# A change to a kernel

A Trainium2 kernel in raw Bass. Each change is traced through the code before it is run; then its result is given, and at the end why.

## The inputs

From the reference program:

~~~python
D_MODEL = 1024
BATCH = 1
SEQ = 256
DEPTH = 1
DEC_BATCH = 8
DEC_SEQ = 8
PAST_LEN = 2048
PAGE_SIZE = 128
LRU_WIDTH = D_MODEL
LRU_HEADS = 16
LRU_BLOCK = LRU_WIDTH // LRU_HEADS
LRU_C = 8.0
CONV_A_WIDTH = 4
SC_WIDTH = D_MODEL
CONV_B_WIDTH = 3
IN_WIDTH = 2 * LRU_WIDTH + 3 * SC_WIDTH + 2 * D_MODEL
N_EXPERTS = 32
TOP_K = 4
D_FF = D_MODEL
SWIGLU_LIMIT = 7.0
SWIGLU_ALPHA = 1.702
MOE_BLOCK = 128
LN_EPS = 1e-5
DEEPNORM_ALPHA = (2.0 * DEPTH) ** 0.25
DEEPNORM_BETA = (8.0 * DEPTH) ** -0.25
kernel_name = "hawk_shortconv_moe_deepnorm_step"
_drawn_inputs = setup_inputs
def setup_inputs(seed: int = 0) -> dict:
    key = jax.random.key(seed)
    ks = jax.random.split(key, 26)
    nrm = lambda k, shape, scale: scale * jax.random.normal(k, shape, jnp.float32)
    u = jax.random.uniform(ks[9], (DEPTH, LRU_WIDTH), jnp.float32, 0.9, 0.999)
    a0 = u ** (1.0 / LRU_C)
    lru_lambda = jnp.log(a0) - jnp.log1p(-a0)
    return {
        "x_prompt": nrm(ks[0], (BATCH, SEQ, D_MODEL), 1.0),
        "x_sample": nrm(ks[1], (DEC_BATCH, DEC_SEQ, D_MODEL), 1.0),
        "state_rglru_h": nrm(ks[2], (DEPTH, DEC_BATCH, LRU_WIDTH), 0.5),
        "state_rglru_conv": nrm(ks[3], (DEPTH, DEC_BATCH, CONV_A_WIDTH - 1, LRU_WIDTH), 1.0),
        "state_shortconv": nrm(ks[4], (DEPTH, DEC_BATCH, CONV_B_WIDTH - 1, SC_WIDTH), 1.0),
        "w_in": nrm(ks[5], (DEPTH, D_MODEL, IN_WIDTH), D_MODEL ** -0.5),
        "b_in": nrm(ks[6], (DEPTH, IN_WIDTH), 0.02),
        "conv_a_w": nrm(ks[7], (DEPTH, CONV_A_WIDTH, LRU_WIDTH), CONV_A_WIDTH ** -0.5),
        "conv_a_b": nrm(ks[8], (DEPTH, LRU_WIDTH), 0.02),
        "lru_wa": nrm(ks[10], (DEPTH, LRU_HEADS, LRU_BLOCK, LRU_BLOCK), LRU_BLOCK ** -0.5),
        "lru_ba": nrm(ks[11], (DEPTH, LRU_WIDTH), 0.02),
        "lru_wx": nrm(ks[12], (DEPTH, LRU_HEADS, LRU_BLOCK, LRU_BLOCK), LRU_BLOCK ** -0.5),
        "lru_bx": nrm(ks[13], (DEPTH, LRU_WIDTH), 0.02),
        "lru_lambda": lru_lambda,
        "conv_b_w": nrm(ks[14], (DEPTH, CONV_B_WIDTH, SC_WIDTH), CONV_B_WIDTH ** -0.5),
        "w_out": nrm(ks[15], (DEPTH, D_MODEL, D_MODEL), DEEPNORM_BETA * D_MODEL ** -0.5),
        "ln1_g": 1.0 + nrm(ks[16], (DEPTH, D_MODEL), 0.02),
        "ln1_b": nrm(ks[17], (DEPTH, D_MODEL), 0.02),
        "router_w": nrm(ks[18], (DEPTH, D_MODEL, N_EXPERTS), D_MODEL ** -0.5),
        "router_b": nrm(ks[19], (DEPTH, N_EXPERTS), 0.01),
        "w_gu": nrm(ks[20], (DEPTH, N_EXPERTS, D_MODEL, 2 * D_FF), D_MODEL ** -0.5),
        "b_gu": nrm(ks[21], (DEPTH, N_EXPERTS, 2 * D_FF), 0.02),
        "w_down": nrm(ks[22], (DEPTH, N_EXPERTS, D_FF, D_MODEL), DEEPNORM_BETA * D_FF ** -0.5),
        "b_down": nrm(ks[23], (DEPTH, N_EXPERTS, D_MODEL), 0.02),
        "ln2_g": 1.0 + nrm(ks[24], (DEPTH, D_MODEL), 0.02),
        "ln2_b": nrm(ks[25], (DEPTH, D_MODEL), 0.02),
    }
def setup_inputs(seed=0):
    import zlib
    import numpy as np
    out = dict(_drawn_inputs(seed))
    spreads = {}
    factors = {'lru_ba': 8.0,
     'lru_bx': 7.129,
     'router_b': 3.084,
     'b_gu': 8.0,
     'b_down': 6.379,
     'ln2_g': 2.85,
     'ln2_b': 2.807}
    for name, (base, spread) in spreads.items():
        noise = np.random.default_rng([zlib.crc32(name.encode()), seed]).standard_normal(out[name].shape)
        drawn = base * np.exp(spread * noise) if base else spread * noise
        out[name] = __import__('jax').numpy.asarray(drawn.astype(out[name].dtype))
    for name, factor in factors.items():
        out[name] = (out[name] * factor).astype(out[name].dtype)
    return out
~~~

## The kernel

This version passes the check below. Parts that the changes do not touch are left out, as marked.

~~~python
from contextlib import ExitStack
import concourse.bass as bass
from concourse import mybir
P = 128
D = 1024
KC = D // P
SEQ, DB, DS = 256, 8, 8
NS = DB * DS
T = SEQ + NS
TILES = [(0, P), (P, P), (2 * P, NS)]
IN_W = 7 * D
NP = 7 * KC
RING = 4
PB = 4
SLOTS, UNITS = 10, 6
WIDE = 4 * D
LOOP = 14
ALONE = (0, LOOP, LOOP + 2)
AHEAD = 3
NE, TOPK, FF = 32, 4, 1024
ROWS = 64
MAX_EXTRA = T * TOPK // ROWS
NB = (T + ROWS - 1) // ROWS
HALF = 512
ALPHA = 2.0 ** 0.25
EPS = 1e-5
LIMIT, SW_ALPHA = 7.0, 1.702
XA, GA, BG, CG, V, MA, MB = range(7)
ORDER = [XA, CG, V, GA, BG, MA, MB]
CAW, CAB, LBA, LBX, LAM, CBW, BIN = 0, 32, 40, 48, 56, 64, 88
NPRM = BIN + 7 * KC
ALU = mybir.AluOpType
ACT = mybir.ActivationFunctionType
AX_X = mybir.AxisListType.X
# ... lines 35 to 37 left out
U32 = mybir.dt.uint32
ds = bass.ds
XB, TB, CB = 2, 3, (4, 6, 4)
LAST_SUMS = ((1, 6), (0, 4), (2, 0))
T_ORDER = (2, 0, 1)
XT_BANK = {2: 5, 0: 0, 1: 2}
PREV, LIST = LOOP - 1, 24
class Chain:
    def __init__(self, eng, sem):
        self.eng, self.sem, self.n, self.off = eng, sem, 0, 0
    def __call__(self, ins):
        ins.then_inc(self.sem, 1)
        self.n += 1
        self.eng.wait_ge(self.sem, self.off + self.n)
def hybrid_layer(nc, x_prompt, x_sample, state_h, state_conv, state_sc, w_in, b_in, conv_a_w,
# ... lines 53 to 57 left out
    with ctx:
        def sb(name, shape, dt=F32):
            return ctx.enter_context(nc.sbuf_tensor(name, shape, dt))
        def sem(name):
            return ctx.enter_context(nc.semaphore(name))
        base = -(-nc.sbuf_base // 32) * 32
        size = (nc.sbuf_usable_end - base) // 32 * 32
        ctx.enter_context(nc.sbuf_tensor("arena", [P, size // 4], F32))
        slot = 4 * WIDE
        XT, X1 = SLOTS * slot, SLOTS * slot + 12 * D
        MID = X1 + 12 * D
        MID_SIZE = 10 * D
        at = [MID + MID_SIZE]
        def place(name, shape, offset, dt=F32):
            return nc.alloc_sbuf_tensor_at(name, shape, dt, offset=base + offset)
        def small_tile(name, shape, dt=F32):
            n = 4
            for d in shape[1:]:
                n *= d
            at[0] += -(-n // 32) * 32
            assert at[0] <= size, at[0] - size
            return place(name, shape, at[0] - -(-n // 32) * 32, dt)
# ... lines 80 to 86 left out
        def in_dsm(n):
            dat[0] += n
            assert dat[0] <= 2 * D
            return dsm[:, dat[0] - n:dat[0]]
# ... lines 91 to 109 left out
        xT = place("xT", [P, KC, T], MID)
# ... lines 111 to 113 left out
        posT4 = small_tile("posT4", [P, T], F32R)
        ident = small_tile("ident", [P, P])
        onehotT = small_tile("onehotT", [P, 2, T], F32R)
        upper = place("upper", [P, P], at[0] - 8 * T)
        ones = place("ones", [P, P], at[0] - 8 * T + 4 * P)
        rb = place("rb", [P, NE], at[0] - 8 * T + 8 * P)
        iota = small_tile("iota", [P, ROWS])[:, :]
        rw = small_tile("rw", [P, KC, NE])
        esel4 = place("esel4", [P, 2, 2, ROWS], at[0] - 4 * KC * NE, F32R)
        posm = small_tile("posm", [P, 3, NE])
        gate = small_tile("gate", [P, 3, NE])
        where4 = small_tile("where4", [P, 2, NE])
        row_at = small_tile("row_at", [P, NB + 1])
        shift = small_tile("shift", [P, NB + 1])[:, :]
        items = small_tile("items", [1, 2, LIST], I32)
# ... lines 129 to 131 left out
        small = small_tile("small", [P, 8])
        row_no = small_tile("row_no", [P, 1])
        PS = ctx.enter_context(nc.psum_tensor("PS", [P, 8, HALF], F32))
# ... lines 135 to 141 left out
        def halves(ap):
            return ap.rearrange("p (a n) -> p a n", a=2)
        def pr(t):
            return t[:, 0:SEQ]
        def sm(t):
            return t[:, SEQ:T].rearrange("p (b s) -> p b s", b=DB)
        mid = place("mid", [P, MID_SIZE // 4], MID)
        xg_sb, xgT_f = (mid[:, i * HALF:(i + 1) * HALF] for i in range(2))
        ys = place("ys", [P, 2, HALF], MID + 8 * HALF, F32R)
        def y_rows(a, low):
            first = ROWS * (a ^ low)
            return ys[first:first + ROWS, a, :]
# ... lines 154 to 161 left out
        pos4 = mid[:, 5 * HALF - 3 * P:5 * HALF].rearrange("p (t a h e) -> p t a h e", t=3, a=2, h=2)
        rat = [0]
        def route(n):
            rat[0] += n
            assert rat[0] <= D
            return x_tok[:, 2, rat[0] - n:rat[0]]
        lg = route(96).rearrange("p (t e) -> p t e", t=3)
        mask = route(96).rearrange("p (t e) -> p t e", t=3)
        cnt, ext, incl, excl = (route(32) for _ in range(4))
        top = route(24).rearrange("p (t k) -> p t k", t=3)
        idx = route(24).bitcast(U32).rearrange("p (t k) -> p t k", t=3)
        idf = route(24).rearrange("p (t k) -> p t k", t=3)
        ek = route(12).rearrange("p (t k) -> p t k", t=3)
        es = route(3)
        tab = route(64).rearrange("p (a e) -> p a e", a=2)
        hit, low = route(32), route(32)
        tabc = route(2)
        prf = route(12)
        oh4 = mid[:, 5 * HALF - 384:5 * HALF].rearrange("p (t k e) -> p t k e", t=3, k=TOPK)
        og4 = mid[:, 2 * HALF:2 * HALF + 384].rearrange("p (t k e) -> p t k e", t=3, k=TOPK)
        x_in = sem("x_in")
        prm_in, st_in, wab_in, misc_in, ln_in = (sem(n) for n in
                                                 ("prm_in", "st_in", "wab_in", "misc_in", "ln_in"))
        raw_in = [sem(f"raw_in{j}") for j in range(RING)]
        hi_ok, lo_ok = sem("hi_ok"), sem("lo_ok")
        wout_in = [sem(f"wout_in{j}") for j in range(4)]
# ... lines 188 to 190 left out
        const_ok, zero_ok, pool_own = sem("const_ok"), sem("zero_ok"), sem("pool_own")
# ... lines 192 to 199 left out
        wout_done, shifted = sem("wout_done"), sem("shifted")
        so_turned, so_ok = sem("so_turned"), sem("so_ok")
        var_ok, std_ok, x1_ok = sem("var_ok"), sem("std_ok"), sem("x1_ok")
        x1_turned, x1T_ok, lg_done, lg_taken = (sem(n) for n in ("x1_turned", "x1T_ok", "lg_done", "lg_taken"))
        top_ok, exp_ok = sem("top_ok"), sem("exp_ok")
        mask_ok, rank_done, gate_ok = sem("mask_ok"), sem("rank_done"), sem("gate_ok")
        pos_ok, pos_turned, posT_ok = sem("pos_ok"), sem("pos_turned"), sem("posT_ok")
        g4_ok, gate_turned, gT_ok = sem("g4_ok"), sem("gate_turned"), sem("gT_ok")
        tab_ok, tab_done, items_ok = sem("tab_ok"), sem("tab_done"), sem("items_ok")
        oh_ok = sem("oh_ok")
        xg_done, xg_ok, tx_done, xgT_ok = (sem(n) for n in ("xg_done", "xg_ok", "tx_done", "xgT_ok"))
        spread_done, ohT_ok = sem("spread_done"), sem("ohT_ok")
        used = sem("used")
# ... lines 213 to 217 left out
        dve_own, dve_end = sem("dve_own"), sem("dve_end")
# ... lines 219 to 223 left out
        def landed(n, it):
            twice = 2 if (n - UNITS * LOOP) % SLOTS < 2 else 1
            return it * (16 * twice) + 16 * (n // SLOTS + 1 + (n % SLOTS < 4))
        def rows_in(i):
            return i + 1 if i < LOOP + 2 else i + 2
        @block.sync
        def _(sp):
            def load_piece(q):
                if q >= RING:
                    sp.wait_ge(lo_ok, q - RING + 1)
                col = ORDER[q % 7] * D + (q // 7) * P
                sp.dma_start(raw[:, q % RING], win_v[:, :, col:col + P]).then_inc(raw_in[q % RING], 16)
            def rows_of_unit(n, e):
                u, e = n % UNITS, ds(n // UNITS, 1) if e is None else ds(e, 1)
                if u < 4:
                    return 2, w_gu[0, e, 2 * u * P:2 * (u + 1) * P, :].rearrange("a (p j) n -> p (a j) n", j=2)
                u -= 4
                return 4, w_down[0, e, 4 * u * P:4 * (u + 1) * P, :].rearrange("a (p j) n -> p (a j) n", j=4)
            def load_unit(n, e=None):
                k, src = rows_of_unit(n, e)
                sp.dma_start(ring[:, n % SLOTS, :].rearrange("p (j n) -> p j n", j=k), src)\
                  .then_inc(unit_in[n % SLOTS], 16)
            def load_half(n, j):
                sp.dma_start(ring[:, n, j * 2 * D:(j + 1) * 2 * D], rows_of_unit(n, None)[1][:, j, :])\
                  .then_inc(unit_in[n], 16)
            load_piece(0)
            sp.dma_start(x_tok[:, 0:2, :], x_prompt[0].rearrange("(t p) d -> p t d", p=P)).then_inc(x_in, 16)
            sp.dma_start(x_tok[0:NS, 2, :], x_sample.rearrange("b s d -> (b s) d")).then_inc(x_in, 16)
            load_piece(1)
            rows = 0
            for src, n in ((conv_a_w, 32), (conv_a_b, 8), (lru_ba, 8), (lru_bx, 8), (lru_lambda, 8), (conv_b_w, 24)):
                v = src[0] if n > 8 else src
                sp.dma_start(vrows[rows:rows + n, 0, :], v.rearrange("a (c p) -> (a c) p", p=P)).then_inc(prm_in, 16)
                rows += n
            sp.dma_start(vrows[0:7 * KC, 1, :], b_in.rearrange("a (c p) -> (a c) p", p=P)).then_inc(prm_in, 16)
# ... lines 259 to 268 left out
            for a in range(2):
                for h in range(2):
# ... lines 271 to 273 left out
                    sp.dma_start(bias_raw[rows, 2 * HALF:3 * HALF],
                                 b_down[0, :, a * HALF:(a + 1) * HALF]).then_inc(bias_in, 16)
            for q in range(4, NP):
                load_piece(q)
                if q % 4 == 3 and q < 7 + 4 * KC:
# ... lines 279 to 281 left out
                    load_half(k // 2, k % 2)
            sp.dma_start(rw[:, :, :], router_w[0].rearrange("(k p) e -> p k e", p=P)).then_inc(misc_in, 16)
            sp.dma_start(rb[:, :], router_b[0:1, :].to_broadcast([P, NE])).then_inc(misc_in, 16)
            sp.dma_start(ln_g, ln1_g[0:1, :].to_broadcast([P, D])).then_inc(ln_in, 16)
            for j in range(4):
                if j < 2:
# ... lines 288 to 292 left out
            load_unit(4)
            sp.dma_start(ln_b, ln1_b[0:1, :].to_broadcast([P, D])).then_inc(ln_in, 16)
            load_unit(6)
            sp.wait_ge(block_ok, KC + 1)
# ... lines 297 to 321 left out
            sp.wait_ge(used, n_more * (2 * UNITS) + (UNITS * NE - SLOTS + 1))
            sp.dma_start(ln2g, ln2_g[0:1, :].to_broadcast([P, D])).then_inc(ln2_in, 16)
            sp.dma_start(ln2b, ln2_b[0:1, :].to_broadcast([P, D])).then_inc(ln2_in, 16)
            for q, (t, _) in enumerate(LAST_SUMS):
                t0, n = TILES[t]
# ... lines 327 to 334 left out
        def _(pool):
            pool.memset(ident[:, :], 0.0).then_inc(pool_own, 1)
            pool.memset(upper[:, :], 1.0).then_inc(pool_own, 1)
            pool.memset(ones[:, :], 1.0).then_inc(const_ok, 1)
            pool.wait_ge(pool_own, 2)
            pool.affine_select(out=ident[:, :], in_=ident[:, :], compare_op=ALU.not_equal, fill=1.0,
                               base=0, pattern=[[-1, P]], channel_multiplier=1).then_inc(const_ok, 1)
            pool.affine_select(out=upper[:, :], in_=upper[:, :], compare_op=ALU.is_gt, fill=0.0,
                               base=0, pattern=[[1, P]], channel_multiplier=-1).then_inc(const_ok, 1)
            pool.memset(wab, 0.0).then_inc(zero_ok, 1)
            pool.iota(iota, pattern=[[1, ROWS]], base=0, channel_multiplier=0,
                      allow_small_or_imprecise_dtypes=True).then_inc(const_ok, 1)
            pool.iota(row_no[:, :], pattern=[[0, 1]], base=0, channel_multiplier=1,
                      allow_small_or_imprecise_dtypes=True).then_inc(const_ok, 1)
            for q, (t, _) in enumerate(LAST_SUMS[:2]):
                n = TILES[t][1]
                pool.wait_ge(scaled_ok, q + 1)
                pool.tensor_tensor(x1[0:n, t, :], x1[0:n, t, :], ln2g[0:n, :], ALU.mult).then_inc(pool_own, 1)
                pool.wait_ge(pool_own, q + 3)
                pool.tensor_tensor(x1[0:n, t, :], x1[0:n, t, :], ln2b[0:n, :], ALU.add).then_inc(out_ok, 1)
        @block.scalar
        def _(act):
            def split_high(q):
                act.wait_ge(raw_in[q % RING], 16 * (q // RING + 1))
                if q >= RING:
                    act.wait_ge(proj_done, q - RING + 1)
                act.activation(w_hi[:, q % RING], raw[:, q % RING], ACT.Copy).then_inc(hi_ok, 1)
# ... lines 362 to 410 left out
            def turned(q):
                t0, n = TILES[T_ORDER[q]]
                act.wait_ge(x1_turned, q + 1)
                b = XT_BANK[T_ORDER[q]]
                if n == P:
                    src = PS[:, b:b + 2, :].rearrange("p a (k m) -> p (a k) m", m=P)
                else:
                    src = PS[:, b, :].rearrange("p (k m) -> p k m", m=n)
                act.activation(xT[:, :, t0:t0 + n], src, ACT.Copy).then_inc(x1T_ok, 1)
            act.wait_ge(wout_done, 1)
            act.activation(x1[0:NS, 2, HALF:D], PS[64:64 + NS, 4, :], ACT.Copy).then_inc(shifted, 1)
            for q, t in enumerate(T_ORDER):
                n = TILES[t][1]
# ... lines 424 to 433 left out
            row = 0
            for dst, n in ((h_prompt[0], 1), (h_sample[0], 8), (conv_prompt[0, 0], 3),
                           (conv_sample[0].rearrange("b j d -> (b j) d"), 24), (sc_prompt[0, 0], 2),
                           (sc_sample[0].rearrange("b j d -> (b j) d"), 16)):
                act.dma_start(dst, so_rows[row:row + n, :]).then_inc(so_out, 16)
                row += n
            act.wait_ge(top_ok, 1)
            act.activation(ek, ek, ACT.Exp).then_inc(exp_ok, 1)
            def take_xg(count):
                act.wait_ge(xg_done, count)
                act.activation(xg_sb, PS[:, XB, :], ACT.Copy).then_inc(xg_ok, 1)
            def take_xgT(count):
                act.wait_ge(tx_done, count)
                act.activation(xgT_f, PS[:, TB, :], ACT.Copy).then_inc(xgT_ok, 1)
            take_xg(1)
            take_xgT(1)
# ... lines 450 to 488 left out
        def _(pe):
            mm = pe.matmul
            def keep_busy(n, bank):
                for _ in range(n):
                    mm(PS[:, bank, 0:P], ones[:, :], ones[:, :], start=True, stop=True)
            pe.wait_ge(const_ok, 1)
            keep_busy(24, 7)
            pe.wait_ge(const_ok, 5)
            pe.wait_ge(x_in, 32)
            for k in range(KC):
# ... lines 499 to 512 left out
            with pe.Fori(0, KC // PB) as g:
                for q in range(7 * PB):
# ... lines 515 to 524 left out
                    if j == 6:
# ... lines 526 to 528 left out
                        for a in range(2):
                            mm(PS[:, 6 + a, 0:T], wcur[:, a, :], xc, start=True, stop=True).then_inc(gates_done, 1)
            pe.wait_ge(proj_taken, KC + 7 * KC)
            def project(t, a, ks):
                t0, n = TILES[t]
                out = PS[64 * a:64 * a + n, 4, :] if t == 2 else PS[0:n, 2 * t + a, :]
                for k in ks:
                    last = mm(out, mixT[:, k, t0:t0 + n], slot_out[:, k // 2, k % 2, a * HALF:(a + 1) * HALF],
                              start=(k == 0), stop=(k == KC - 1))
                return last
# ... lines 539 to 551 left out
            def turn_x1(q):
                n = TILES[T_ORDER[q]][1]
                pe.wait_ge(x1_ok, q + 1)
                for k in range(KC):
                    b = XT_BANK[T_ORDER[q]] + (k * n) // HALF
                    o = (k * n) % HALF
                    last = pe.transpose(PS[:, b, o:o + n], x1[0:n, T_ORDER[q], k * P:(k + 1) * P], ident[0:n, 0:n])
                last.then_inc(x1_turned, 1)
            def logits(q):
                t = T_ORDER[q]
                t0, n = TILES[t]
                pe.wait_ge(x1T_ok, q + 1)
                for k in range(KC):
                    last = mm(PS[0:n, 4, t * NE:(t + 1) * NE], xT[:, k, t0:t0 + n], rw[:, k, :],
                              start=(k == 0), stop=(k == KC - 1))
                return last
            pe.wait_ge(misc_in, 32)
            turn_x1(0)
            turn_x1(1)
            pe.wait_ge(gates_taken, 2 + 2 * KC)
            for k in range(KC):
                last = pe.transpose(PS[0:54, 6 + k // 4, (k % 4) * P:(k % 4 + 1) * P], so[:, k, :], ident[:, :])
            last.then_inc(so_turned, 1)
            logits(0)
            logits(1)
            keep_busy(3, 1)
            turn_x1(2)
            keep_busy(2, 1)
            logits(2).then_inc(lg_done, 1)
            keep_busy(12, 1)
            pe.wait_ge(mask_ok, 1)
            for t in range(4):
                terms = [(ones, u) for u in range(min(t, 3))] + ([(upper, t)] if t < 3 else [])
                for q, (m, u) in enumerate(terms):
                    last = mm(PS[:, 5, t * NE:(t + 1) * NE], m[:, :], mask[:, u, :],
                              start=(q == 0), stop=(q == len(terms) - 1))
            last.then_inc(rank_done, 1)
            pe.wait_ge(so_ok, 1)
            def gather(count):
                pe.wait_ge(oh_ok, count)
                for t, (t0, n) in enumerate(TILES):
                    for a in range(2):
                        last = mm(PS[64 * a:64 * a + 64, XB, :], onehot[0:n, t, :],
                                  x1[0:n, t, a * HALF:(a + 1) * HALF], start=(t == 0), stop=(t == 2))
                last.then_inc(xg_done, 1)
            def turn_x(src, done):
                for v in range(2):
                    for j in range(2):
                        last = pe.transpose(PS[:, TB, (2 * v + j) * P:(2 * v + j + 1) * P],
                                            src[:, 2 * P * v + j:2 * P * (v + 1):2], ident[:, :])
                last.then_inc(done, 1)
            def turn_h(src, done):
                for j in range(4):
                    last = pe.transpose(PS[:, TB, j * P:(j + 1) * P], src[:, j:HALF:4], ident[:, :])
                last.then_inc(done, 1)
            def combine(t, par, bank):
                t0, n = TILES[t]
                for a in range(2):
                    last = mm(PS[0:n, bank + a, :], onehotT[:, par, t0:t0 + n], ys[:, a, :], start=True, stop=True)
                last.then_inc(c_done, 1)
            keep_busy(6, 1)
            gather(1)
            pe.wait_ge(g4_ok, 1)
            for t, (t0, n) in enumerate(TILES):
                last = pe.transpose(PS[:, 7, t0:t0 + n], gate4[0:n, t], ident[0:n, 0:n])
            last.then_inc(gate_turned, 1)
            pe.wait_ge(tab_ok, 1)
# ... lines 619 to 628 left out
            def unit(n, it):
                pe.wait_ge(unit_in[n % SLOTS], landed(n, it))
                return ring[:, n % SLOTS, :]
            def chosen(par):
                return esel4[:, par].rearrange("p a r -> p (a r)")
            def add_bias(par):
                for b in range(2):
                    mm(PS[:, b, :], chosen(par), bias4[:, b, :], start=True, stop=False)
            def gated_bias(t, bank):
                t0, n = TILES[t]
                for a in range(2):
                    rows = slice(64 * a, 64 * a + 64)
                    mm(PS[0:n, bank + a, :], gT_hi[rows, t0:t0 + n], bias4[rows, 2, :], start=True, stop=False)
                    last = mm(PS[0:n, bank + a, :], gT_lo[rows, t0:t0 + n], bias4[rows, 2, :], start=False, stop=True)
                last.then_inc(c_done, 1)
            def one_expert(i, it):
                s, n = i % 2, UNITS * i
                def sum_up(t):
                    if i == 0:
                        gated_bias(t, CB[t])
                    else:
                        combine(t, 1 - s, CB[t])
                pe.wait_ge(xgT_ok, 2 * it + rows_in(i))
                if i in ALONE:
                    add_bias(s)
                for u in range(4):
                    w = unit(n + u, it)
                    for j in range(2):
                        for b in range(2):
                            for a in range(2):
                                o = 2 * D * j + (2 * b + a) * HALF
                                last = mm(PS[64 * a:64 * a + 64, b, :], xgT[:, 2 * (u % 2) + j, u // 2, :],
                                          w[:, o:o + HALF], start=False, stop=(u == 3 and j == 1))
                    last.then_inc(used, 1)
                if i == 0:
                    pe.wait_ge(posT_ok, 1)
                mm(PS[:, TB, 0:T], chosen(s), posT4[:, :], start=True, stop=True).then_inc(spread_done, 1)
                if i > 0:
                    pe.wait_ge(ylo_ok, 2 * it + i)
# ... lines 668 to 679 left out
                if i + 1 < NE:
                    if i + 1 not in ALONE:
                        add_bias(1 - s)
                    pe.wait_ge(xg_ok, 2 * it + (rows_in(i) + 1))
                    pe.wait_ge(hT_ok, 2 * it + (i + 1))
                    turn_x(xg_sb, tx_done)
# ... lines 686 to 705 left out
            gather(2 * n_more + rows_in(LOOP + 2))
            pe.wait_ge(xg_ok, 2 * n_more + rows_in(LOOP + 2))
            turn_x(xg_sb, tx_done)
            for i in range(LOOP + 2, NE):
# ... lines 710 to 715 left out
        def _(dve):
            link = Chain(dve, dve_own)
            dve.memset(xa_p[:, 0:3], 0.0).then_inc(xa_free, 1)
            link(dve.memset(cv_p[:, 0:2], 0.0))
            def split_low(q):
                dve.wait_ge(hi_ok, q + 1)
                dve.tensor_tensor(w_lo[:, q % RING], raw[:, q % RING], w_hi[:, q % RING].bitcast(F32),
                                  ALU.subtract).then_inc(lo_ok, 1)
            split_low(0)
            for k in range(KC):
                dve.wait_ge(proj_taken, k + 1)
                dve.tensor_tensor(x_lo[:, k, :], PS[:, k % 6, 0:T], x_hi[:, k, :].bitcast(F32), ALU.subtract)\
                   .then_inc(xlo_ok, 1)
            split_low(1)
            dve.wait_ge(gates_taken, 1)
# ... lines 731 to 734 left out
            link(dve.tensor_scalar(q, lam, -1.0, None, ALU.mult))
            dve.tensor_tensor(ab, lam, q, ALU.max).then_inc(prm_ok, 1)
            link(dve.tensor_scalar(sp2, q, 0.0, None, ALU.max))
            split_low(2)
# ... lines 739 to 747 left out
            link(dve.scalar_tensor_tensor(out=q, in0=q, scalar=2.0, in1=sp2, op0=ALU.mult, op1=ALU.add))
            dve.tensor_scalar(sp2, q, 2.0, None, ALU.mult).then_inc(prm_ok, 1)
            dve.wait_ge(gates_taken, 2)
            dve.memset(small[:, :], 0.0).then_inc(block_ok, 1)
            def par(col, c):
                return prm[:, ds(c + col, 1)]
            def stt(out, in0, scalar, in1, op0, op1):
                return dve.scalar_tensor_tensor(out=out, in0=in0, scalar=scalar, in1=in1, op0=op0, op1=op1)
            dve.wait_ge(wab_in, 64)
            split_low(3)
            for c in range(KC):
                def ahead(j):
                    if 7 * c + j < NP:
                        split_low(7 * c + j)
                def taken(j):
                    dve.wait_ge(proj_taken, c * 7 + (KC + j))
                def state(lo, n):
                    return stT[:, ds(c, 1), lo:lo + n].rearrange("p a r -> p (a r)")
                def rows_of(lo, n):
                    return so[:, ds(c, 1), lo:lo + n].rearrange("p a r -> p (a r)")
                def by_seq(ap, j):
                    return ap.rearrange("p (b j) -> p b j", j=j)
# ... lines 770 to 828 left out
            def statistics(t, n, src, h):
                link(dve.bn_stats(stat[0:n, t, h, :], src[:, h, :]))
            def normalise(t, n, src, count, g, b):
                link(dve.bn_aggr(mv[0:n, t, 0:2], stat[0:n, t, :, :]))
                dve.tensor_scalar(mv[0:n, t, 2:3], mv[0:n, t, 1:2], (4 if count < 3 else 1) * EPS, None, ALU.add)\
                   .then_inc(var_ok, 1)
                dve.wait_ge(var_ok, count + 1)
                if b is not None:
                    stt(halves(x1[0:n, t, :]), src, mv[0:n, t, 0:1], halves(g[0:n, :]), ALU.subtract, ALU.mult)
                dve.wait_ge(std_ok, count + 1)
                v, r, w = (mv[0:n, t, k:k + 1] for k in (2, 4, 5))
                link(dve.reciprocal(r, mv[0:n, t, 3:4]))
                link(stt(w, r, v, r, ALU.mult, ALU.mult))
                link(dve.tensor_scalar(w, w, -0.5, 1.5, ALU.mult, ALU.add))
                link(dve.tensor_tensor(r, r, w, ALU.mult))
                if b is None:
                    return stt(mv[0:n, t, 6:7], mv[0:n, t, 0:1], -1.0, r, ALU.mult, ALU.mult)
                return stt(x1[0:n, t, :], x1[0:n, t, :], r, b[0:n, :], ALU.mult, ALU.add)
            dve.wait_ge(ln_in, 32)
            for q, t in enumerate(T_ORDER):
                n = TILES[t][1]
                for h in range(2):
                    dve.wait_ge(wout_done, 1 if t == 2 else 2 * t + 2 + h)
                    cols = slice(h * HALF, (h + 1) * HALF)
                    if t == 2 and h == 1:
                        dve.wait_ge(shifted, 1)
                        mixed = x1[0:n, t, cols]
                    else:
                        mixed = PS[0:n, 2 * t + h, :]
                    link(stt(x1[0:n, t, cols], x_tok[0:n, t, cols], 2 * ALPHA, mixed, ALU.mult, ALU.add))
                    statistics(t, n, halves(x1[0:n, t, :]), h)
                normalise(t, n, halves(x1[0:n, t, :]), q, ln_g, ln_b).then_inc(x1_ok, 1)
            dve.wait_ge(wout_done, 5)
            dve.memset(lg[:, 2, :], 0.0)
            dve.memset(items[0:1, :, :], 0.0).then_inc(zero_ok, 1)
            id4 = ident[:, :].rearrange("p (a h e) -> p a h e", a=2, h=2)
            dve.tensor_tensor(where4[:, :, :], id4[:, :, 0, :], id4[:, :, 1, :], ALU.add)
            link(dve.tensor_scalar(shift, iota[:, 0:NB + 1], float(ROWS), None, ALU.mult))
            for a in range(2):
                rows = slice(a * ROWS, (a + 1) * ROWS)
                dve.tensor_scalar(row_at[rows, :], shift[rows, :], row_no[rows, 0:1], float(-a * ROWS),
                                  ALU.add, ALU.add)
            dve.wait_ge(zero_ok, 2)
            dve.tensor_copy(items[0:1, 0, 0:3], iota[0:1, PREV:PREV + 3])
            dve.wait_ge(lg_done, 1)
            dve.wait_ge(misc_in, 32)
            dve.wait_ge(x1_ok, 3)
            dve.tensor_tensor(lg[:, 0:2, :], PS[:, 4, 0:2 * NE].rearrange("p (t e) -> p t e", t=2),
                              rb[:, :].unsqueeze(1).to_broadcast([P, 2, NE]), ALU.add)
            link(dve.tensor_copy(small[:, 0:1], ones[:, 0:1]))
            link(dve.tensor_tensor(lg[0:NS, 2, :], PS[0:NS, 4, 2 * NE:3 * NE], rb[0:NS, :], ALU.add))
            for t in range(3):
                last = dve.max(top[:, t, :], lg[:, t, :])
            link(last)
            for t in range(3):
                last = dve.max_index(idx[:, t, :], top[:, t, :], lg[:, t, :])
            link(last)
            dve.tensor_copy(idf, idx)
            dve.tensor_tensor(ek, top[:, :, 0:TOPK], top[:, :, 0:1].to_broadcast([P, 3, TOPK]), ALU.subtract)\
               .then_inc(top_ok, 1)
            dve.wait_ge(top_ok, 1)
            for t in range(3):
                last = dve.tensor_tensor(oh4[:, t], iota[:, 0:NE].unsqueeze(1).to_broadcast([P, TOPK, NE]),
                                         idf[:, t, 0:TOPK].unsqueeze(2).to_broadcast([P, TOPK, NE]), ALU.is_equal)
            link(last)
            link(dve.tensor_reduce(mask, oh4.rearrange("p t k e -> p t e k"), AX_X, ALU.add))
            dve.memset(mask[NS:P, 2, :], 0.0).then_inc(mask_ok, 1)
            dve.wait_ge(exp_ok, 1)
            link(dve.tensor_reduce(es, ek, AX_X, ALU.add))
            link(dve.reciprocal(es, es))
            link(dve.tensor_tensor(ek, ek, es.unsqueeze(2).to_broadcast([P, 3, TOPK]), ALU.mult))
            for t in range(3):
                last = dve.tensor_tensor(og4[:, t], oh4[:, t],
                                         ek[:, t, :].unsqueeze(2).to_broadcast([P, TOPK, NE]), ALU.mult)
            link(last)
            link(dve.tensor_reduce(gate[:, :, :], og4.rearrange("p t k e -> p t e k"), AX_X, ALU.add))
            dve.memset(gate[NS:P, 2, :], 0.0).then_inc(gate_ok, 1)
            dve.wait_ge(gate_ok, 1)
            dve.memset(pos4, 0.0)
            dve.wait_ge(rank_done, 1)
            dve.tensor_copy(cnt, PS[:, 5, 3 * NE:4 * NE])
            link(stt(posm[:, :, :], PS[:, 5, 0:3 * NE].rearrange("p (t e) -> p t e", t=3), 1.0, mask, ALU.add, ALU.mult))
            link(dve.tensor_scalar(posm[:, :, :], posm[:, :, :], -1.0, None, ALU.add))
            def pick(par, e, b=None):
                for t in range(3):
                    if b is None:
                        dve.tensor_scalar(onehot[:, t, :], iota, posm[:, t, e:e + 1], None, ALU.is_equal)
                    else:
                        dve.tensor_scalar(onehot[:, t, :], iota, shift[:, ds(b, 1)], posm[:, t, ds(e, 1)],
                                          ALU.add, ALU.is_equal)
                dve.tensor_copy(esel4[:, par], where4[:, :, ds(e, 1)].to_broadcast([P, 2, ROWS])).then_inc(oh_ok, 1)
            pick(0, 0)
            for h in range(2):
                last = dve.tensor_copy(pos4[:, :, h, 0, :], posm[:, :, :])
            last.then_inc(pos_ok, 1)
            dve.tensor_copy(gate4, gate[:, :, :].unsqueeze(2).to_broadcast([P, 3, 4, NE])).then_inc(g4_ok, 1)
            link(dve.tensor_scalar(ext, cnt, float(ROWS), None, ALU.is_gt))
            for b in range(2, NB):
                link(stt(ext, cnt, float(b * ROWS), ext, ALU.is_gt, ALU.add))
            link(dve.tensor_tensor_scan(incl, ones[:, 0:NE], ext, 0.0, ALU.mult, ALU.add))
            link(dve.tensor_tensor(excl, incl, ext, ALU.subtract))
            link(dve.tensor_scalar(low, excl, row_no[:, 0:1], None, ALU.is_le))
            link(stt(hit, incl, row_no[:, 0:1], low, ALU.is_gt, ALU.mult))
            dve.tensor_tensor(tab[:, 0, :], hit, iota[:, 0:NE], ALU.mult)
            link(stt(low, excl, row_no[:, 0:1], hit, ALU.subtract, ALU.mult))
            link(stt(tab[:, 1, :], hit, float(NB - 1), low, ALU.mult, ALU.add))
            dve.tensor_reduce(tabc, tab, AX_X, ALU.add).then_inc(tab_ok, 1)
            link(dve.tensor_scalar(prf[0:1, 0:10], iota[0:1, 0:20:2], incl[0:1, NE - 1:NE], None, ALU.is_lt))
            link(dve.tensor_reduce(prf[0:1, 10:11], prf[0:1, 0:10], AX_X, ALU.add))
            dve.tensor_scalar(pairs[0:1, 0:1], prf[0:1, 10:11], 1.0, None, ALU.add)
            dve.tensor_copy(pairs[0:1, 1:2], prf[0:1, 10:11])
            dve.wait_ge(tab_done, 1)
            dve.tensor_copy(items[0:1, 0, 3:LIST], PS[0:1, 5, 128:128 + LIST - 3])
            dve.tensor_scalar(items[0:1, 1, 3:LIST], PS[0:1, 5, 128 + NE:128 + NE + LIST - 3], -1.0, float(NB),
                              ALU.mult, ALU.add).then_inc(items_ok, 1)
            def add(t, e, count, bank):
                n = TILES[t][1]
                dve.wait_ge(c_done, count)
                return stt(halves(y_acc[0:n, t, :]), PS[0:n, bank:bank + 2, :], gate[0:n, t, ds(e, 1)],
                           halves(y_acc[0:n, t, :]), ALU.mult, ALU.add)
            def listed(i):
                return dve.value_load(items[0:1, 0, ds(i, 1)], min_val=0, max_val=NE - 1)
            def part(i):
                return dve.value_load(items[0:1, 1, ds(i, 1)], min_val=0, max_val=NB)
            def begin(t, count, bank):
                n = TILES[t][1]
                dve.wait_ge(c_done, count)
                return stt(halves(y_acc[0:n, t, :]), halves(x1[0:n, t, :]), ALPHA, PS[0:n, bank:bank + 2, :],
                           ALU.mult, ALU.add)
            def low_part(count):
                for a in range(2):
                    dve.wait_ge(yhi_ok, count * 2 + (a - 1))
                    last = dve.tensor_tensor(y_rows(a, 1), PS[64 * a:64 * a + 64, XB, :], y_rows(a, 0).bitcast(F32),
                                             ALU.subtract)
                last.then_inc(ylo_ok, 1)
            def one_expert(i, it, before, row, following):
# ... lines 965 to 971 left out
                if i + 1 < NE:
                    dve.wait_ge(xg_done, 2 * it + rows_in(i))
                    pick(1 - s, *following)
                dve.wait_ge(used, 2 * UNITS * it + (UNITS * i + 4))
                dve.tensor_scalar(gm, gm, LIMIT, None, ALU.min).then_inc(gm_ok, 1)
                link(dve.tensor_scalar(up, up, LIMIT, -LIMIT, ALU.min, ALU.max))
                dve.wait_ge(spread_done, 2 * it + (i + 1))
                dve.tensor_scalar(onehotT[:, s, :], PS[:, TB, 0:T], row, None, ALU.is_equal).then_inc(ohT_ok, 1)
                dve.wait_ge(th_ok, 2 * it + (i + 1))
                link(stt(th, th, 1.0, gm, ALU.add, ALU.mult))
                stt(th, up, 1.0, th, ALU.add, ALU.mult).then_inc(h_ok, 1)
                if i == 0:
                    dve.wait_ge(so_out, 96)
# ... lines 985 to 1012 left out
            for q, (t, bank) in enumerate(LAST_SUMS):
# ... lines 1014 to 1018 left out
                if q < 2:
                    normalise(t, n, y, q + 3, None, None).then_inc(spread_ok, 1)
                else:
                    normalise(t, n, y, q + 3, ln2g, ln2b).then_inc(last_ok, 1)
_INS = ["x_prompt", "x_sample", "state_rglru_h", "state_rglru_conv", "state_shortconv", "w_in", "b_in", "conv_a_w",
        "conv_a_b", "lru_wa", "lru_ba", "lru_wx", "lru_bx", "lru_lambda", "conv_b_w", "w_out", "ln1_g", "ln1_b",
        "router_w", "router_b", "w_gu", "b_gu", "w_down", "b_down", "ln2_g", "ln2_b"]
_OUTS = [(1, SEQ, D), (DB, DS, D), (1, 1, D), (1, 1, 3, D), (1, 1, 2, D), (1, DB, D), (1, DB, 3, D), (1, DB, 2, D)]
def kernel(**inputs):
# ... lines 1028 to 1033 left out
    for name in _INS:
        a = _np.ascontiguousarray(inputs[name])
        arrays[f"in_{name}"] = a
        args.append(nc.dram_tensor(f"in_{name}", a.shape, _mybir.dt.from_np(a.dtype), kind="ExternalInput").ap())
    for i, shape in enumerate(_OUTS):
        args.append(nc.dram_tensor(f"out_{i}", shape, _mybir.dt.float32, kind="ExternalOutput").ap())
# ... lines 1040 to 1043 left out
~~~

## The check

Each version is built for the chip and then run in the instruction-level simulator with its race detector on. The run must end, and the outputs must be finite and agree with the reference within bounds. A version can fail by a data race, a semaphore race, a deadlock, NaN or inf, wrong values, a read of memory that it has not written, or a refusal by the build. The simulator fills memory that was never written with NaN and refuses most reads of bytes that still belong to an earlier tile.

## Change 1, to the kernel above

~~~diff
--- before.py
+++ after.py
@@ -41,7 +41,9 @@
 LAST_SUMS = ((1, 6), (0, 4), (2, 0))
 T_ORDER = (2, 0, 1)
 XT_BANK = {2: 5, 0: 0, 1: 2}
+LG_BANK = {2: 4, 0: 5, 1: 0}
 PREV, LIST = LOOP - 1, 24
+LOWEST, HIGHEST = -3.0e38, 3.0e38
 class Chain:
     def __init__(self, eng, sem):
         self.eng, self.sem, self.n, self.off = eng, sem, 0, 0
@@ -117,6 +119,8 @@
         upper = place("upper", [P, P], at[0] - 8 * T)
         ones = place("ones", [P, P], at[0] - 8 * T + 4 * P)
         rb = place("rb", [P, NE], at[0] - 8 * T + 8 * P)
+        upper_r = place("upper_r", [P, P], at[0] - 8 * T + 8 * P + 4 * NE, F32R)
+        ones_r = place("ones_r", [P, P], at[0] - 8 * T + 12 * P + 4 * NE, F32R)
         iota = small_tile("iota", [P, ROWS])[:, :]
         rw = small_tile("rw", [P, KC, NE])
         esel4 = place("esel4", [P, 2, 2, ROWS], at[0] - 4 * KC * NE, F32R)
@@ -165,20 +169,19 @@
             rat[0] += n
             assert rat[0] <= D
             return x_tok[:, 2, rat[0] - n:rat[0]]
-        lg = route(96).rearrange("p (t e) -> p t e", t=3)
-        mask = route(96).rearrange("p (t e) -> p t e", t=3)
-        cnt, ext, incl, excl = (route(32) for _ in range(4))
+        lg = route(120).rearrange("p (t e) -> p t e", t=3)
+        left = route(120).rearrange("p (t e) -> p t e", t=3)
+        route(96)
+        mask = place("mask", [P, 3, NE], XT + 8 * D + 4 * (rat[0] - 96), F32R)
+        mask_f = mask[:, :, :].bitcast(F32)
+        ext, incl, excl = (route(32) for _ in range(3))
         top = route(24).rearrange("p (t k) -> p t k", t=3)
-        idx = route(24).bitcast(U32).rearrange("p (t k) -> p t k", t=3)
-        idf = route(24).rearrange("p (t k) -> p t k", t=3)
-        ek = route(12).rearrange("p (t k) -> p t k", t=3)
+        ek = route(96).rearrange("p (t e) -> p t e", t=3)
         es = route(3)
         tab = route(64).rearrange("p (a e) -> p a e", a=2)
         hit, low = route(32), route(32)
         tabc = route(2)
         prf = route(12)
-        oh4 = mid[:, 5 * HALF - 384:5 * HALF].rearrange("p (t k e) -> p t k e", t=3, k=TOPK)
-        og4 = mid[:, 2 * HALF:2 * HALF + 384].rearrange("p (t k e) -> p t k e", t=3, k=TOPK)
         x_in = sem("x_in")
         prm_in, st_in, wab_in, misc_in, ln_in = (sem(n) for n in
                                                  ("prm_in", "st_in", "wab_in", "misc_in", "ln_in"))
@@ -203,6 +206,7 @@
         x1_turned, x1T_ok, lg_done, lg_taken = (sem(n) for n in ("x1_turned", "x1T_ok", "lg_done", "lg_taken"))
         top_ok, exp_ok = sem("top_ok"), sem("exp_ok")
         mask_ok, rank_done, gate_ok = sem("mask_ok"), sem("rank_done"), sem("gate_ok")
+        consts_r, cnt_done = sem("consts_r"), sem("cnt_done")
         pos_ok, pos_turned, posT_ok = sem("pos_ok"), sem("pos_turned"), sem("posT_ok")
         g4_ok, gate_turned, gT_ok = sem("g4_ok"), sem("gate_turned"), sem("gT_ok")
         tab_ok, tab_done, items_ok = sem("tab_ok"), sem("tab_done"), sem("items_ok")
@@ -342,7 +346,7 @@
             pool.affine_select(out=upper[:, :], in_=upper[:, :], compare_op=ALU.is_gt, fill=0.0,
                                base=0, pattern=[[1, P]], channel_multiplier=-1).then_inc(const_ok, 1)
             pool.memset(wab, 0.0).then_inc(zero_ok, 1)
-            pool.iota(iota, pattern=[[1, ROWS]], base=0, channel_multiplier=0,
+            pool.iota(iota, pattern=[[1, ROWS]], base=1, channel_multiplier=0,
                       allow_small_or_imprecise_dtypes=True).then_inc(const_ok, 1)
             pool.iota(row_no[:, :], pattern=[[0, 1]], base=0, channel_multiplier=1,
                       allow_small_or_imprecise_dtypes=True).then_inc(const_ok, 1)
@@ -437,7 +441,7 @@
                            (sc_sample[0].rearrange("b j d -> (b j) d"), 16)):
                 act.dma_start(dst, so_rows[row:row + n, :]).then_inc(so_out, 16)
                 row += n
-            act.wait_ge(top_ok, 1)
+            act.wait_ge(top_ok, 3)
             act.activation(ek, ek, ACT.Exp).then_inc(exp_ok, 1)
             def take_xg(count):
                 act.wait_ge(xg_done, count)
@@ -560,10 +564,13 @@
             def logits(q):
                 t = T_ORDER[q]
                 t0, n = TILES[t]
+                out = PS[0:n, LG_BANK[t], t * NE:(t + 1) * NE]
+                mm(out, ones[0:1, 0:n], rb[0:1, :], start=True, stop=False)
+                if q == 2:
+                    keep_busy(2, 1)
                 pe.wait_ge(x1T_ok, q + 1)
                 for k in range(KC):
-                    last = mm(PS[0:n, 4, t * NE:(t + 1) * NE], xT[:, k, t0:t0 + n], rw[:, k, :],
-                              start=(k == 0), stop=(k == KC - 1))
+                    last = mm(out, xT[:, k, t0:t0 + n], rw[:, k, :], start=False, stop=(k == KC - 1))
                 return last
             pe.wait_ge(misc_in, 32)
             turn_x1(0)
@@ -572,20 +579,21 @@
             for k in range(KC):
                 last = pe.transpose(PS[0:54, 6 + k // 4, (k % 4) * P:(k % 4 + 1) * P], so[:, k, :], ident[:, :])
             last.then_inc(so_turned, 1)
-            logits(0)
-            logits(1)
+            logits(0).then_inc(lg_done, 1)
+            logits(1).then_inc(lg_done, 1)
             keep_busy(3, 1)
             turn_x1(2)
-            keep_busy(2, 1)
             logits(2).then_inc(lg_done, 1)
             keep_busy(12, 1)
             pe.wait_ge(mask_ok, 1)
-            for t in range(4):
-                terms = [(ones, u) for u in range(min(t, 3))] + ([(upper, t)] if t < 3 else [])
-                for q, (m, u) in enumerate(terms):
-                    last = mm(PS[:, 5, t * NE:(t + 1) * NE], m[:, :], mask[:, u, :],
-                              start=(q == 0), stop=(q == len(terms) - 1))
-            last.then_inc(rank_done, 1)
+            pe.wait_ge(consts_r, 1)
+            mm(PS[:, 5, 0:3 * NE], upper_r[:, :], mask[:, :, :].rearrange("p t e -> p (t e)"), start=True, stop=False)
+            mm(PS[:, 5, NE:3 * NE], ones_r[:, :], mask[:, 0:2, :].rearrange("p t e -> p (t e)"),
+               start=False, stop=False)
+            mm(PS[:, 5, 2 * NE:3 * NE], ones_r[:, :], mask[:, 0, :], start=False, stop=True).then_inc(rank_done, 1)
+            for t in range(3):
+                last = mm(PS[:, 5, 3 * NE:4 * NE], ones_r[:, :], mask[:, t, :], start=(t == 0), stop=(t == 2))
+            last.then_inc(cnt_done, 1)
             pe.wait_ge(so_ok, 1)
             def gather(count):
                 pe.wait_ge(oh_ok, count)
@@ -609,7 +617,7 @@
                 for a in range(2):
                     last = mm(PS[0:n, bank + a, :], onehotT[:, par, t0:t0 + n], ys[:, a, :], start=True, stop=True)
                 last.then_inc(c_done, 1)
-            keep_busy(6, 1)
+            keep_busy(3, 1)
             gather(1)
             pe.wait_ge(g4_ok, 1)
             for t, (t0, n) in enumerate(TILES):
@@ -648,9 +656,9 @@
                         gated_bias(t, CB[t])
                     else:
                         combine(t, 1 - s, CB[t])
-                pe.wait_ge(xgT_ok, 2 * it + rows_in(i))
                 if i in ALONE:
                     add_bias(s)
+                pe.wait_ge(xgT_ok, 2 * it + rows_in(i))
                 for u in range(4):
                     w = unit(n + u, it)
                     for j in range(2):
@@ -721,6 +729,9 @@
                 dve.wait_ge(hi_ok, q + 1)
                 dve.tensor_tensor(w_lo[:, q % RING], raw[:, q % RING], w_hi[:, q % RING].bitcast(F32),
                                   ALU.subtract).then_inc(lo_ok, 1)
+            dve.wait_ge(const_ok, 3)
+            dve.tensor_copy(upper_r[:, :], upper[:, :])
+            dve.tensor_copy(ones_r[:, :], ones[:, :]).then_inc(consts_r, 1)
             split_low(0)
             for k in range(KC):
                 dve.wait_ge(proj_taken, k + 1)
@@ -859,56 +870,39 @@
                     statistics(t, n, halves(x1[0:n, t, :]), h)
                 normalise(t, n, halves(x1[0:n, t, :]), q, ln_g, ln_b).then_inc(x1_ok, 1)
             dve.wait_ge(wout_done, 5)
-            dve.memset(lg[:, 2, :], 0.0)
+            dve.memset(lg[:, 2, 0:NE], 0.0)
+            dve.memset(lg[:, :, NE:], LOWEST)
             dve.memset(items[0:1, :, :], 0.0).then_inc(zero_ok, 1)
             id4 = ident[:, :].rearrange("p (a h e) -> p a h e", a=2, h=2)
             dve.tensor_tensor(where4[:, :, :], id4[:, :, 0, :], id4[:, :, 1, :], ALU.add)
-            link(dve.tensor_scalar(shift, iota[:, 0:NB + 1], float(ROWS), None, ALU.mult))
+            link(dve.tensor_scalar(shift, iota[:, 0:NB + 1], -1.0, float(ROWS), ALU.add, ALU.mult))
             for a in range(2):
                 rows = slice(a * ROWS, (a + 1) * ROWS)
-                dve.tensor_scalar(row_at[rows, :], shift[rows, :], row_no[rows, 0:1], float(-a * ROWS),
+                dve.tensor_scalar(row_at[rows, :], shift[rows, :], row_no[rows, 0:1], float(1 - a * ROWS),
                                   ALU.add, ALU.add)
             dve.wait_ge(zero_ok, 2)
-            dve.tensor_copy(items[0:1, 0, 0:3], iota[0:1, PREV:PREV + 3])
-            dve.wait_ge(lg_done, 1)
-            dve.wait_ge(misc_in, 32)
+            dve.tensor_copy(items[0:1, 0, 0:3], iota[0:1, PREV - 1:PREV + 2])
             dve.wait_ge(x1_ok, 3)
-            dve.tensor_tensor(lg[:, 0:2, :], PS[:, 4, 0:2 * NE].rearrange("p (t e) -> p t e", t=2),
-                              rb[:, :].unsqueeze(1).to_broadcast([P, 2, NE]), ALU.add)
-            link(dve.tensor_copy(small[:, 0:1], ones[:, 0:1]))
-            link(dve.tensor_tensor(lg[0:NS, 2, :], PS[0:NS, 4, 2 * NE:3 * NE], rb[0:NS, :], ALU.add))
-            for t in range(3):
-                last = dve.max(top[:, t, :], lg[:, t, :])
-            link(last)
-            for t in range(3):
-                last = dve.max_index(idx[:, t, :], top[:, t, :], lg[:, t, :])
-            link(last)
-            dve.tensor_copy(idf, idx)
-            dve.tensor_tensor(ek, top[:, :, 0:TOPK], top[:, :, 0:1].to_broadcast([P, 3, TOPK]), ALU.subtract)\
-               .then_inc(top_ok, 1)
-            dve.wait_ge(top_ok, 1)
-            for t in range(3):
-                last = dve.tensor_tensor(oh4[:, t], iota[:, 0:NE].unsqueeze(1).to_broadcast([P, TOPK, NE]),
-                                         idf[:, t, 0:TOPK].unsqueeze(2).to_broadcast([P, TOPK, NE]), ALU.is_equal)
-            link(last)
-            link(dve.tensor_reduce(mask, oh4.rearrange("p t k e -> p t e k"), AX_X, ALU.add))
-            dve.memset(mask[NS:P, 2, :], 0.0).then_inc(mask_ok, 1)
+            for q, t in enumerate(T_ORDER):
+                n = TILES[t][1]
+                dve.wait_ge(lg_done, q + 1)
+                link(dve.tensor_copy(lg[0:n, t, 0:NE], PS[0:n, LG_BANK[t], t * NE:(t + 1) * NE]))
+                link(dve.max(top[:, t, :], lg[:, t, 0:NE]))
+                dve.tensor_scalar(ek[:, t, :], lg[:, t, 0:NE], top[:, t, 0:1], None, ALU.subtract).then_inc(top_ok, 1)
+                link(dve.memset(top[:, t, TOPK:], LOWEST))
+                link(dve.match_replace(left[:, t, :], top[:, t, :], lg[:, t, :], HIGHEST))
+                last = dve.tensor_tensor(mask[:, t, :], left[:, t, 0:NE], lg[:, t, 0:NE], ALU.is_gt)
+                if t == 2:
+                    link(last)
+                    link(dve.memset(mask_f[NS:P, 2, :], 0.0))
+            last.then_inc(mask_ok, 1)
+            dve.memset(pos4, 0.0)
+            dve.wait_ge(mask_ok, 1)
             dve.wait_ge(exp_ok, 1)
+            link(dve.tensor_tensor(ek, ek, mask_f, ALU.mult))
             link(dve.tensor_reduce(es, ek, AX_X, ALU.add))
-            link(dve.reciprocal(es, es))
-            link(dve.tensor_tensor(ek, ek, es.unsqueeze(2).to_broadcast([P, 3, TOPK]), ALU.mult))
-            for t in range(3):
-                last = dve.tensor_tensor(og4[:, t], oh4[:, t],
-                                         ek[:, t, :].unsqueeze(2).to_broadcast([P, TOPK, NE]), ALU.mult)
-            link(last)
-            link(dve.tensor_reduce(gate[:, :, :], og4.rearrange("p t k e -> p t e k"), AX_X, ALU.add))
-            dve.memset(gate[NS:P, 2, :], 0.0).then_inc(gate_ok, 1)
-            dve.wait_ge(gate_ok, 1)
-            dve.memset(pos4, 0.0)
             dve.wait_ge(rank_done, 1)
-            dve.tensor_copy(cnt, PS[:, 5, 3 * NE:4 * NE])
-            link(stt(posm[:, :, :], PS[:, 5, 0:3 * NE].rearrange("p (t e) -> p t e", t=3), 1.0, mask, ALU.add, ALU.mult))
-            link(dve.tensor_scalar(posm[:, :, :], posm[:, :, :], -1.0, None, ALU.add))
+            link(stt(posm[:, :, :], PS[:, 5, 0:3 * NE].rearrange("p (t e) -> p t e", t=3), 1.0, mask_f, ALU.add, ALU.mult))
             def pick(par, e, b=None):
                 for t in range(3):
                     if b is None:
@@ -921,7 +915,13 @@
             for h in range(2):
                 last = dve.tensor_copy(pos4[:, :, h, 0, :], posm[:, :, :])
             last.then_inc(pos_ok, 1)
+            link(dve.tensor_scalar(es, es, 1.0, None, ALU.max))
+            link(dve.reciprocal(es, es))
+            dve.tensor_tensor(gate[:, :, :], ek, es.unsqueeze(2).to_broadcast([P, 3, NE]), ALU.mult).then_inc(gate_ok, 1)
+            dve.wait_ge(gate_ok, 1)
             dve.tensor_copy(gate4, gate[:, :, :].unsqueeze(2).to_broadcast([P, 3, 4, NE])).then_inc(g4_ok, 1)
+            dve.wait_ge(cnt_done, 1)
+            cnt = PS[:, 5, 3 * NE:4 * NE]
             link(dve.tensor_scalar(ext, cnt, float(ROWS), None, ALU.is_gt))
             for b in range(2, NB):
                 link(stt(ext, cnt, float(b * ROWS), ext, ALU.is_gt, ALU.add))
@@ -933,12 +933,12 @@
             link(stt(low, excl, row_no[:, 0:1], hit, ALU.subtract, ALU.mult))
             link(stt(tab[:, 1, :], hit, float(NB - 1), low, ALU.mult, ALU.add))
             dve.tensor_reduce(tabc, tab, AX_X, ALU.add).then_inc(tab_ok, 1)
-            link(dve.tensor_scalar(prf[0:1, 0:10], iota[0:1, 0:20:2], incl[0:1, NE - 1:NE], None, ALU.is_lt))
+            link(dve.tensor_scalar(prf[0:1, 0:10], iota[0:1, 0:20:2], incl[0:1, NE - 1:NE], None, ALU.is_le))
             link(dve.tensor_reduce(prf[0:1, 10:11], prf[0:1, 0:10], AX_X, ALU.add))
             dve.tensor_scalar(pairs[0:1, 0:1], prf[0:1, 10:11], 1.0, None, ALU.add)
             dve.tensor_copy(pairs[0:1, 1:2], prf[0:1, 10:11])
             dve.wait_ge(tab_done, 1)
-            dve.tensor_copy(items[0:1, 0, 3:LIST], PS[0:1, 5, 128:128 + LIST - 3])
+            dve.tensor_scalar(items[0:1, 0, 3:LIST], PS[0:1, 5, 128:128 + LIST - 3], -1.0, 0.0, ALU.add, ALU.max)
             dve.tensor_scalar(items[0:1, 1, 3:LIST], PS[0:1, 5, 128 + NE:128 + NE + LIST - 3], -1.0, float(NB),
                               ALU.mult, ALU.add).then_inc(items_ok, 1)
             def add(t, e, count, bank):
~~~

### Trace

1. The hunks, in order.
   - `LG_BANK` gives each logits tile its own PSUM bank (4, 5, 0). `LOWEST` and `HIGHEST` are added.
   - `upper_r` and `ones_r` (F32R) are placed inside the `onehotT` bytes.
   - The `route` list changes: `lg` and `left` are 3x40, `mask` is an F32R alias, `ek` is 3x32, and `cnt`, `idx`, `idf`, `oh4`, `og4` go.
   - `consts_r` and `cnt_done` are new semaphores. `iota` starts at 1. ACT waits `top_ok` 3.
   - `logits` adds the bias by matmul and counts `lg_done` per tile.
   - The rank matmuls become F32R in bank 5, with `rank_done` before the count matmuls and `cnt_done` after.
   - `keep_busy(6, 1)` becomes 3. `add_bias` moves ahead of the `xgT_ok` wait.
   - DVE selects by `match_replace`; positions and the table follow the 1-based `iota`.

2. Do the new constants fit? `onehotT` is 2*320*4 = 2560 bytes. `upper` takes 0-512, `ones` 512-1024, `rb` 1024-1152, `upper_r` 1152-1664, `ones_r` 1664-2176. All fit without overlap. The first printed `onehotT` write waits on `spread_done`, which PE issues after the rank and count matmuls, and matmuls complete in program order. DVE copies after `const_ok` 3, meaning `ones`, `ident` and `upper` on one Pool queue, and PE waits `consts_r`. The placement is sound.

3. The routing area: 120+120+96+96+24+96+3+64+64+2+12 = 697 floats, under 1024. `mask` starts at float 240 of `x_tok[:, 2]`, matching `route(96)`, if `x_tok` sits at `XT`; that placement is left out, though `XT` spans 12*D, exactly three tiles.

4. Are the logits banks free at the earlier bias matmul? q=0 writes bank 4; `turn_x1(0)` waited for `x1_ok` 1, after DVE read rows 0-63 and `shifted` covered ACT's rows 64-127. q=1 writes bank 5, where the tile 2 transposes were; `logits(0)` had waited `x1T_ok` 1. q=2 writes bank 0, emptied at `x1T_ok` 2, waited for by `logits(1)`. While DVE reads bank 4 PE is in bank 5, then 1, 2-3 and 0. Bank 1's `keep_busy` also follows `x1T_ok` 2. The operands `ones[0:1, 0:n]` and `rb[0:1, :]` are both F32 with K=1, and `misc_in` 32 precedes them.

5. Selection, first trip t=2, n=64. Rows 64-127 of `lg` are zeroed, the pad columns are LOWEST, and `zero_ok` 2 orders those writes. `max` gives eight values; entries 4-7 become LOWEST, matching the eight pads, so `match_replace` marks four logits. `left > lg` gives ones there, and `memset(mask_f[NS:P, 2, :], 0.0)` clears the absent rows. On trips t=0 and t=1 all 128 rows are copied. `mask_ok` rides on the last comparison. Whether the builder objects to zeros written through an F32 alias of an F32R operand is not settled by the Trainium skill; zero is unchanged by rounding.

6. Gates: `top_ok` counts 3, one for each slice of `ek`, before ACT's Exp. After the mask, absent rows have `es` = 0, raised to 1 before `reciprocal`; real rows already have `es` at least 1 from exp(0). No inf arises. `gate` becomes zero off the chosen experts.

7. Does the 1-based `iota` match everywhere printed? `posm` is (rank+1)*mask, so rank 0 matches iota 1 and unchosen 0 matches nothing. `shift` is (iota-1)*64: 0, 64, and so on to 320. `row_at` gains 1. `tab` sums e+1, then -1 and max 0. `is_le` on 1,3,5 replaces `is_lt` on 0,2,4. `iota[PREV-1]` is 13 = PREV. Values agree throughout.

8. `dve.memset(pos4, 0.0)` now precedes `mask_ok`. `pos4` is floats 2176-2560 of `mid`, the tail of `xT` (8*320 = 2560). DVE has waited `lg_done` 3, so PE has finished reading `xT`. No race there.

9. `add_bias(s)` for i=0, 14 and 16 no longer waits `xgT_ok`. For i=0, bank 0 was read by DVE before `mask_ok`, and `esel4` is covered by `oh_ok` in `gather`. For i=14, expert 13's `hT_ok` wait precedes. What guards `bias4`, and i=16's predecessor, lies partly in left-out lines and stays undecided. The removed copy of ones into `small[:, 0:1]` has no printed reader.

10. Rank and count share bank 5. PE: `mm(PS[:, 5, 2 * NE:3 * NE], ... stop=True).then_inc(rank_done, 1)`, then three matmuls to `PS[:, 5, 3 * NE:4 * NE]`, and only the third raises `cnt_done`. DVE: `dve.wait_ge(rank_done, 1)`, then `stt(posm..., PS[:, 5, 0:3 * NE] ...)`. Does anything hold DVE until the count matmuls finish? `dve.wait_ge(cnt_done, 1)` comes only after `pick`, `pos4` and `gate4`. PE has no wait between the two groups. So columns 0-95 may be read while columns 96-127 of the same bank, all four quadrants, are written.

11. Disjoint columns do not help. The PSUM page of the Trainium skill says a TensorE write and a VectorE read in one bank and quadrant collide even at different addresses, and asks for semaphores by bank. The removed code raised `rank_done` after all ten matmuls, so the overlap is new. Timing favours the matmuls finishing first: DVE has `memset(pos4)`, a multiply and a reduce between `mask_ok` and the read. That is likely in time, yet no semaphore expresses it.

12. Within the group, the first matmul starts columns 0-95, the second adds to 32-95 and the third to 64-95; the bits are set, so sums are right. The later start clears bits only, leaving the rank data. `cnt` read straight from PSUM follows `cnt_done`, and the table matmul in bank 5 needs `tab_ok`.

13. Weighing: values, space and the other orderings hold in the printed lines. The one access without an ordering is DVE's `posm` read in bank 5 against PE's count writes, possible rather than certain by timing, and it is met before any later doubt. The forecast is a PSUM bank conflict reported as a data race, with a real chance that the simulated times keep the two apart.

Verdict before the run: it fails with a data race (chance of passing: 42 in 100).

### Result

The version failed with a data race.

~~~text
PsumBankConflict: PSUM bank conflict (core 0): DVE READ(PS) and the earlier PE WRITE(PS) both use PSUM bank 5, partitions 0-31, and nothing orders them: the earlier instruction is PE instruction #1548 and engine DVE is only synchronized with PE instructions through #1545.
Prior Instruction I-2964 :  PE Matmult out=[dt.float32@PS_set+2656:[[4096, 128], [1, 32]]] in=[dt.float32r@mask_92_set+64:[[96, 128], [1, 32]], dt.float32r@ones_r_72_set:[[128, 128], [1, 128]]] start_tensor_calc=False stop_tensor_calc=True tile_size=(128, 128) tile_position=(0, 0)  update:S[cnt_done]++1
Current Instruction I-6872 : DVE TensorScalarPtr wait:S[rank_done]>=1 out=[dt.float32@posm_76_set:[[96, 128], [1, 96]]] in=[dt.float32@PS_set+2560:[[4096, 128], [1, 96]], 1, dt.float32@mask_92_set:[[96, 128], [1, 96]]] op0=AluOpType.add reverse0=False op1=AluOpType.mult reverse1=False apply_transpose=False is_tensor_scalar_addr=False is_scalar_tensor_tensor=True is_tensor_tensor_scan=False negate_second_output=False  update:S[dve_own]++1
~~~

## Trying a fix

Steps 10 and 11 found it. `I-6872` is the `posm` read, synchronized only through PE #1545, the `rank_done` matmul. `I-2964`, PE #1548, is the third count matmul, raising `cnt_done`. Counting in bank 4 separates the accesses and keeps the early rank release.

~~~diff
--- before.py
+++ after.py
@@ -593,5 +593,5 @@
             mm(PS[:, 5, 2 * NE:3 * NE], ones_r[:, :], mask[:, 0, :], start=False, stop=True).then_inc(rank_done, 1)
             for t in range(3):
-                last = mm(PS[:, 5, 3 * NE:4 * NE], ones_r[:, :], mask[:, t, :], start=(t == 0), stop=(t == 2))
+                last = mm(PS[:, 4, 3 * NE:4 * NE], ones_r[:, :], mask[:, t, :], start=(t == 0), stop=(t == 2))
             last.then_inc(cnt_done, 1)
             pe.wait_ge(so_ok, 1)
@@ -922,5 +922,5 @@
             dve.tensor_copy(gate4, gate[:, :, :].unsqueeze(2).to_broadcast([P, 3, 4, NE])).then_inc(g4_ok, 1)
             dve.wait_ge(cnt_done, 1)
-            cnt = PS[:, 5, 3 * NE:4 * NE]
+            cnt = PS[:, 4, 3 * NE:4 * NE]
             link(dve.tensor_scalar(ext, cnt, float(ROWS), None, ALU.is_gt))
             for b in range(2, NB):
~~~

The `posm` read keeps bank 5 while the counts fill bank 4. DVE's logits read of bank 4 ends before `mask_ok`, and every `cnt` read ends before `tab_ok`, which PE awaits before `gated_bias` reuses the bank. No semaphore count or space changes. The remaining risk is a hidden fault: `add_bias` ahead of `xgT_ok` for i=16, or a left-out use of bank 4. A pass is the likelier outcome. Chance of passing: 77 in 100.

The patched version passed the check.

The pass confirms that the bank 5 conflict is gone and that no further fault was reported; the patched version was not run on a chip. The patch cures the fault: the `posm` read and the count matmuls use different banks, and no wait is added, so their overlap stays allowed. It gives up nothing of the change. The two edits were tested only together, and the printed code shows no further place to mend. That no left-out line uses bank 4 in between rests on the pass, not on printed code.

## Why change 1 failed

The rule comes from the message and from the Trainium skill's PSUM page: a TensorE write and a VectorE read that use one bank and quadrant at once collide, even at disjoint columns. Before the change `rank_done` rode on the loop's last matmul, counts included, so DVE's wait covered them all. By that page a chip would be harmed whenever the two accesses overlap in time (not run).

The trace in hindsight. Steps 10 and 11 decided it, with the right pair and cause. Step 11 is false in one number: "after all ten matmuls". The removed loop issues 1 + 2 + 3 + 3 = 9. The conclusion stands, since the ninth raised `rank_done`. Step 8 is wrong that `dve.memset(pos4, 0.0)` precedes `mask_ok`: it follows the comparison that raises `mask_ok` and precedes only DVE's own `dve.wait_ge(mask_ok, 1)`, as step 11 takes it; the step's conclusion stands, since DVE has waited `lg_done` 3 either way.

Step 11's expectation that the matmuls probably finish first did not help: the checker reports the missing order. Step 3's placement of `x_tok` and step 9's `bias4` and expert 16 rested on left-out lines. The pass of the patched version shows that the check raises no objection to those, nor to the F32 alias memset in step 5; it settles nothing about a chip.

To carry over. When a semaphore increment is moved earlier in a run of matmuls so that a reader can start sooner, check whether the matmuls left behind it write the same PSUM bank and quadrants that the reader touches, whatever their columns.
